# Ordering of Activation and DVE accesses to shared PSUM banks in the gated delta-rule heads

A Trainium2 kernel in raw Bass, reviewed for correctness before it was run.

## The reference

~~~python
import math
import jax, jax.numpy as jnp
from jax import lax
import numpy as np
D_MODEL = 1024
BATCH = 1
SEQ = 512
DEPTH = 2
CHUNK = 64
N_A = DEPTH - DEPTH // 2
N_B = DEPTH // 2
EPS = 1e-6
DN_HEADS = 8
DN_HEAD_DIM = 128
DN_W = DN_HEADS * DN_HEAD_DIM
DN_CONV = 4
SW_Q_HEADS = 16
SW_KV_HEADS = 2
SW_HEAD_DIM = 64
SW_W = SW_Q_HEADS * SW_HEAD_DIM
SW_KV_W = SW_KV_HEADS * SW_HEAD_DIM
WINDOW = 128
WINDOW_CHUNKS = WINDOW // CHUNK
MEM_LEN = 256
MEM_HEADS = 4
MEM_HEAD_DIM = 128
MEM_W = MEM_HEADS * MEM_HEAD_DIM
D_FF = -(-8 * D_MODEL // (3 * 256)) * 256
A_IN = 4 * DN_W + 2 * DN_HEADS + MEM_W
A_OUT = DN_W + MEM_W
B_IN = SW_W + MEM_W
B_OUT = SW_W + MEM_W
kernel_name = 'yoco_gated_deltanet_swa_sink_alibi_memory'
def rms_norm(x, g):
    xf = x.astype(jnp.float32)
    y = xf * lax.rsqrt(jnp.mean(xf * xf, axis=-1, keepdims=True) + EPS)
    return (y * g.astype(jnp.float32)).astype(x.dtype)
def l2_norm(x):
    xf = x.astype(jnp.float32)
    return xf * lax.rsqrt(jnp.sum(xf * xf, axis=-1, keepdims=True) + EPS)
def alibi_slopes(n):
    return jnp.exp2(-8.0 * jnp.arange(1, n + 1, dtype=jnp.float32) / n)
def causal_depthwise_conv(x, w):
    k = w.shape[0]
    return lax.conv_general_dilated(
        x, w[:, None, :].astype(x.dtype), window_strides=(1,), padding=[(k - 1, 0)],
        dimension_numbers=('NWC', 'WIO', 'NWC'), feature_group_count=x.shape[-1])
def gated_delta_rule(q, k, v, g, beta):
    f32 = jnp.float32
    B, S, H, Dk = q.shape
    Dv = v.shape[-1]
    N = S // CHUNK
    def to_chunks(t):
        return t.astype(f32).reshape(B, N, CHUNK, H, -1).transpose(0, 3, 1, 2, 4)
    q, k, v = to_chunks(q), to_chunks(k), to_chunks(v)
    g = g.astype(f32).reshape(B, N, CHUNK, H).transpose(0, 3, 1, 2)
    beta = beta.astype(f32).reshape(B, N, CHUNK, H).transpose(0, 3, 1, 2)
    g = jnp.cumsum(g, axis=-1)
    idx = jnp.arange(CHUNK)
    tril = idx[:, None] >= idx[None, :]
    strict = idx[:, None] > idx[None, :]
    decay = jnp.exp(jnp.where(tril, g[..., :, None] - g[..., None, :], -jnp.inf))
    k_beta = k * beta[..., None]
    v_beta = v * beta[..., None]
    m = jnp.where(strict, jnp.einsum('bhncd,bhnsd->bhncs', k_beta, k) * decay, 0.0)
    eye = jnp.eye(CHUNK, dtype=f32)
    t_inv = lax.linalg.triangular_solve(eye + m, jnp.broadcast_to(eye, m.shape), left_side=True,
                                        lower=True, unit_diagonal=True)
    u = t_inv @ v_beta
    w = t_inv @ (k_beta * jnp.exp(g)[..., None])
    attn_intra = jnp.where(tril, jnp.einsum('bhncd,bhnsd->bhncs', q, k) * decay, 0.0)
    q_dec = q * jnp.exp(g)[..., None]
    k_dec = k * jnp.exp(g[..., -1:] - g)[..., None]
    g_last = jnp.exp(g[..., -1])
    def step(state, inp):
        qd, kd, u_c, w_c, a_c, gl = inp
        v_new = u_c - jnp.einsum('bhcd,bhde->bhce', w_c, state)
        o = jnp.einsum('bhcd,bhde->bhce', qd, state) + jnp.einsum('bhcs,bhse->bhce', a_c, v_new)
        state = state * gl[..., None, None] + jnp.einsum('bhcd,bhce->bhde', kd, v_new)
        return state, o
    xs = tuple(jnp.moveaxis(t, 2, 0) for t in (q_dec, k_dec, u, w, attn_intra, g_last))
    _, o = lax.scan(step, jnp.zeros((B, H, Dk, Dv), f32), xs)
    return o.transpose(1, 0, 3, 2, 4).reshape(B, S, H, Dv)
def memory_attention(mq, mem_n, w_mem_kv, q_norm, k_norm):
    B, S, _ = mq.shape
    M = mem_n.shape[1]
    kv = mem_n @ w_mem_kv
    mk, mv = jnp.split(kv, 2, axis=-1)
    q = rms_norm(mq.reshape(B, S, MEM_HEADS, MEM_HEAD_DIM), q_norm)
    k = rms_norm(mk.reshape(B, M, MEM_HEADS, MEM_HEAD_DIM), k_norm)
    v = mv.reshape(B, M, MEM_HEADS, MEM_HEAD_DIM)
    s = jnp.einsum('bshd,bmhd->bhsm', q, k).astype(jnp.float32) * (MEM_HEAD_DIM ** -0.5)
    p = jax.nn.softmax(s, axis=-1).astype(v.dtype)
    o = jnp.einsum('bhsm,bmhd->bshd', p, v)
    return o.reshape(B, S, MEM_W)
def sliding_window_attention(q, k, v, sinks):
    f32 = jnp.float32
    B, S, Hq, Dh = q.shape
    Hkv = k.shape[2]
    G = Hq // Hkv
    N = S // CHUNK
    W = WINDOW_CHUNKS
    L = W * CHUNK
    qb = q.reshape(B, N, CHUNK, Hkv, G, Dh)
    pad = [(0, 0), ((W - 1) * CHUNK, 0), (0, 0), (0, 0)]
    kc = jnp.pad(k, pad).reshape(B, N + W - 1, CHUNK, Hkv, Dh)
    vc = jnp.pad(v, pad).reshape(B, N + W - 1, CHUNK, Hkv, Dh)
    kb = jnp.concatenate([kc[:, j:j + N] for j in range(W)], axis=2)
    vb = jnp.concatenate([vc[:, j:j + N] for j in range(W)], axis=2)
    qi = jnp.arange(CHUNK)
    kl = jnp.arange(L)
    dist = jnp.abs(qi[:, None] + (W - 1) * CHUNK - kl[None, :]).astype(f32)
    valid = (jnp.arange(N)[:, None] - (W - 1) + kl[None, :] // CHUNK) >= 0
    slopes = alibi_slopes(Hq).reshape(Hkv, G)
    s = jnp.einsum('bnqkgd,bnlkd->bnkgql', qb, kb).astype(f32) * (Dh ** -0.5)
    s = s - slopes[:, :, None, None] * dist
    s = jnp.where(valid[None, :, None, None, None, :], s, -jnp.inf)
    sink = sinks.astype(f32).reshape(Hkv, G)[None, None, :, :, None, None]
    mx = jnp.maximum(jnp.max(s, axis=-1, keepdims=True), sink)
    p = jnp.exp(s - mx)
    p = p / (jnp.sum(p, axis=-1, keepdims=True) + jnp.exp(sink - mx))
    o = jnp.einsum('bnkgql,bnlkd->bnqkgd', p.astype(vb.dtype), vb)
    return o.reshape(B, S, Hq * Dh)
def swiglu(h, w_gate_up, w_down):
    gate, up = jnp.split(h @ w_gate_up, 2, axis=-1)
    return (jax.nn.silu(gate) * up) @ w_down
def mixer_a(x, mem_n, norm, w_in, conv_w, a_log, dt_bias, out_norm, w_out,
            w_mem_kv, mq_norm, mk_norm):
    B, S, _ = x.shape
    h = rms_norm(x, norm)
    proj = h @ w_in
    qkv, z, b, a, mq = jnp.split(
        proj, [3 * DN_W, 4 * DN_W, 4 * DN_W + DN_HEADS, 4 * DN_W + 2 * DN_HEADS], axis=-1)
    qkv = jax.nn.silu(causal_depthwise_conv(qkv, conv_w))
    q, k, v = jnp.split(qkv, 3, axis=-1)
    q = l2_norm(q.reshape(B, S, DN_HEADS, DN_HEAD_DIM)) * (DN_HEAD_DIM ** -0.5)
    k = l2_norm(k.reshape(B, S, DN_HEADS, DN_HEAD_DIM))
    v = v.reshape(B, S, DN_HEADS, DN_HEAD_DIM)
    beta = jax.nn.sigmoid(b.astype(jnp.float32))
    g = -jnp.exp(a_log.astype(jnp.float32)) * jax.nn.softplus(
        a.astype(jnp.float32) + dt_bias.astype(jnp.float32))
    o = gated_delta_rule(q, k, v, g, beta)
    o = rms_norm(o, out_norm) * jax.nn.silu(z.reshape(B, S, DN_HEADS, DN_HEAD_DIM).astype(jnp.float32))
    o = o.reshape(B, S, DN_W).astype(x.dtype)
    m = memory_attention(mq, mem_n, w_mem_kv, mq_norm, mk_norm)
    return jnp.concatenate([o, m], axis=-1) @ w_out
def mixer_b(x, shared_k, shared_v, mem_n, norm, w_in, q_norm, sinks, w_out,
            w_mem_kv, mq_norm, mk_norm):
    B, S, _ = x.shape
    h = rms_norm(x, norm)
    q, mq = jnp.split(h @ w_in, [SW_W], axis=-1)
    q = rms_norm(q.reshape(B, S, SW_Q_HEADS, SW_HEAD_DIM), q_norm)
    o = sliding_window_attention(q, shared_k, shared_v, sinks)
    m = memory_attention(mq, mem_n, w_mem_kv, mq_norm, mk_norm)
    return jnp.concatenate([o, m], axis=-1) @ w_out
def shared_kv(x, kv_norm, w_kv, k_norm):
    B, S, _ = x.shape
    k, v = jnp.split(rms_norm(x, kv_norm) @ w_kv, 2, axis=-1)
    k = rms_norm(k.reshape(B, S, SW_KV_HEADS, SW_HEAD_DIM), k_norm)
    v = v.reshape(B, S, SW_KV_HEADS, SW_HEAD_DIM)
    return k, v
def setup_inputs(seed: int = 0) -> dict:
    key = jax.random.key(seed)
    ks = iter(jax.random.split(key, 32))
    f32 = jnp.float32
    def nrm(shape, scale):
        return jax.random.normal(next(ks), shape, f32) * scale
    def gain(shape):
        return 1.0 + 0.02 * jax.random.normal(next(ks), shape, f32)
    x = nrm((BATCH, SEQ, D_MODEL), 1.0)
    mem = nrm((BATCH, MEM_LEN, D_MODEL), 1.0)
    a_norm = gain((N_A, D_MODEL))
    a_w_in = nrm((N_A, D_MODEL, A_IN), D_MODEL ** -0.5)
    a_conv = nrm((N_A, DN_CONV, 3 * DN_W), DN_CONV ** -0.5)
    a_A_log = jnp.log(jax.random.uniform(next(ks), (N_A, DN_HEADS), f32, 1.0, 16.0))
    dt = jnp.exp(jax.random.uniform(next(ks), (N_A, DN_HEADS), f32,
                                    math.log(1e-3), math.log(1e-1)))
    a_dt_bias = dt + jnp.log(-jnp.expm1(-dt))
    a_out_norm = gain((N_A, DN_HEAD_DIM))
    a_w_out = nrm((N_A, A_OUT, D_MODEL), A_OUT ** -0.5)
    kv_norm = gain((D_MODEL,))
    w_kv = nrm((D_MODEL, 2 * SW_KV_W), D_MODEL ** -0.5)
    k_norm = gain((SW_HEAD_DIM,))
    b_norm = gain((N_B, D_MODEL))
    b_w_in = nrm((N_B, D_MODEL, B_IN), D_MODEL ** -0.5)
    b_q_norm = gain((N_B, SW_HEAD_DIM))
    b_sinks = nrm((N_B, SW_Q_HEADS), 0.5)
    b_w_out = nrm((N_B, B_OUT, D_MODEL), B_OUT ** -0.5)
    mem_norm = gain((DEPTH, D_MODEL))
    w_mem_kv = nrm((DEPTH, D_MODEL, 2 * MEM_W), D_MODEL ** -0.5)
    mem_q_norm = gain((DEPTH, MEM_HEAD_DIM))
    mem_k_norm = gain((DEPTH, MEM_HEAD_DIM))
    ffn_norm = gain((DEPTH, D_MODEL))
    w_gate_up = nrm((DEPTH, D_MODEL, 2 * D_FF), D_MODEL ** -0.5)
    w_down = nrm((DEPTH, D_FF, D_MODEL), D_FF ** -0.5)
    return dict(x=x, mem=mem, a_norm=a_norm, a_w_in=a_w_in, a_conv=a_conv, a_A_log=a_A_log,
                a_dt_bias=a_dt_bias, a_out_norm=a_out_norm, a_w_out=a_w_out, kv_norm=kv_norm,
                w_kv=w_kv, k_norm=k_norm, b_norm=b_norm, b_w_in=b_w_in, b_q_norm=b_q_norm,
                b_sinks=b_sinks, b_w_out=b_w_out, mem_norm=mem_norm, w_mem_kv=w_mem_kv,
                mem_q_norm=mem_q_norm, mem_k_norm=mem_k_norm, ffn_norm=ffn_norm,
                w_gate_up=w_gate_up, w_down=w_down)
def reference(x, mem, a_norm, a_w_in, a_conv, a_A_log, a_dt_bias, a_out_norm, a_w_out,
              kv_norm, w_kv, k_norm, b_norm, b_w_in, b_q_norm, b_sinks, b_w_out,
              mem_norm, w_mem_kv, mem_q_norm, mem_k_norm, ffn_norm, w_gate_up, w_down):
    shared_k = shared_v = None
    for i in range(DEPTH):
        mem_n = rms_norm(mem, mem_norm[i])
        if i < N_A:
            x = x + mixer_a(x, mem_n, a_norm[i], a_w_in[i], a_conv[i], a_A_log[i], a_dt_bias[i],
                            a_out_norm[i], a_w_out[i], w_mem_kv[i], mem_q_norm[i], mem_k_norm[i])
        else:
            j = i - N_A
            x = x + mixer_b(x, shared_k, shared_v, mem_n, b_norm[j], b_w_in[j], b_q_norm[j],
                            b_sinks[j], b_w_out[j], w_mem_kv[i], mem_q_norm[i], mem_k_norm[i])
        x = x + swiglu(rms_norm(x, ffn_norm[i]), w_gate_up[i], w_down[i])
        if i == N_A - 1:
            shared_k, shared_v = shared_kv(x, kv_norm, w_kv, k_norm)
    return x
_drawn_inputs = setup_inputs
def setup_inputs(seed=0):
    import zlib
    import numpy as np
    out = dict(_drawn_inputs(seed))
    spreads = {}
    factors = {'a_norm': 3.127,
     'a_out_norm': 5.144,
     'kv_norm': 8.0,
     'k_norm': 8.0,
     'b_norm': 8.0,
     'b_q_norm': 8.0,
     'b_sinks': 8.0,
     'mem_norm': 8.0,
     'mem_q_norm': 8.0,
     'mem_k_norm': 8.0,
     'ffn_norm': 2.828}
    for name, (base, spread) in spreads.items():
        noise = np.random.default_rng([zlib.crc32(name.encode()), seed]).standard_normal(out[name].shape)
        drawn = base * np.exp(spread * noise) if base else spread * noise
        out[name] = __import__('jax').numpy.asarray(drawn.astype(out[name].dtype))
    for name, factor in factors.items():
        out[name] = (out[name] * factor).astype(out[name].dtype)
    return out
~~~

## The kernel before

This version failed with a data race:

~~~text
PsumBankConflict: PSUM bank conflict (core 0): Activation READ(bank) and the earlier DVE READ(bank) both use PSUM bank 3, partitions 0-31, and nothing orders them: the earlier instruction is DVE instruction #99 and engine Activation is only synchronized with DVE instructions through #98. Two engines may not access one 2048-byte PSUM bank within the same 32-partition quadrant at the same time, reads included and whether or not their bytes overlap (here partitions 0-127 on DVE and 0-127 on Activation): the bank is one single-ported RAM per partition and the hardware does not arbitrate. On trn2 the NEFF runs to completion and NRT reports TRAINIUM_NC_ERROR_TYPE_PSUM_COLLISION (NRT_EXEC_COMPLETED_WITH_ERR, code 1004), a colliding read can return corrupted data and a colliding Activation or DVE write is mostly dropped; measured for every pairing of a PE write, an Activation read or write and a DVE read or write in one block, clean across quadrants and across banks. Order the two with a semaphore wait, or put them on different banks. (neuron-cc's scheduler fences such pairs, in a pass concourse does not run; Tile serializes the accesses to each PSUM bank.)
Prior Instruction I-11539 : DVE TensorTensor wait:S[mt_done]>=1 out=[dt.float32@bank_set+2560:[[4096, 128], [1, 512]]] in=[dt.float32@bank_set+1536:[[4096, 128], [1, 512]], dt.float32@sq_c_set+640:[[1536, 128], [0, 4], [1, 128]]] op=AluOpType.mult  update:S[z_pre]++1
[cut]
~~~

Parts that the change does not touch are left out, as marked.

~~~python
import math
from contextlib import ExitStack
import numpy as np
import concourse.bass as bass
from concourse import mybir
F32 = mybir.dt.float32
F32R = mybir.dt.float32r
ALU = mybir.AluOpType
ACT = mybir.ActivationFunctionType
AX = mybir.AxisListType
P = 128
D_MODEL = 1024
SEQ = 512
MEM_LEN = 256
DN_HEADS = 8
DN_W = DN_HEADS * P
MEM_HEADS = 4
MEM_W = MEM_HEADS * P
SW_HEADS = 16
SW_DIM = 64
SW_KV = 2
D_FF = -(-8 * D_MODEL // (3 * 256)) * 256
EPS = 1e-6
KT = D_MODEL // P
NT = SEQ // P
MT_ = MEM_LEN // P
CAT = (DN_W + MEM_W) // P
HALF = D_FF // P // 2
WIN = 3 * SW_DIM
LEVELS = 7
QPB = P // SW_DIM
# ... lines 32 to 41 left out
N_BLOCKS, N_TILES = _b, _n
LAST = _order[-1][0]
OUT_SUB = (CAT // 2, CAT // 2)
DOWN_SUB = ((HALF + 1) // 2, HALF // 2)
RING = 4
# ... lines 47 to 52 left out
COLS = {}
# ... lines 54 to 61 left out
N_COLS = _c
(IDENT, ONES, ONES64, TRIU, NEG_LOWER, LEVEL0) = range(6)
N_SQ = 6 + LEVELS - 1
# ... lines 65 to 84 left out
KR, KS, KRS = 14, 18, 15
(CQ, CK, CV, SZ, QN, KN, TT, ZZ, AT, MM, PM, DD, EG, VB, KBG, KDEC, E0, E1, EC) = range(19)
WS = 19
def yoco_kernel(nc, x, mem, w_stream, w_out, w_down, w_ba, cols_in, squares_in, dist_in, out):
    with ExitStack() as ctx:
        def sb(name, shape, dt=F32):
            return ctx.enter_context(nc.sbuf_tensor(name, shape, dt))
        def sem(name):
            return ctx.enter_context(nc.semaphore(name))
# ... lines 94 to 107 left out
        bank = ctx.enter_context(nc.psum_tensor("bank", [P, 8, 512], F32))
        class S:
# ... lines 110 to 179 left out
            at_done = sem("at_done")
            mt_done = sem("mt_done")
            z_pre = sem("z_pre")
            z_done = sem("z_done")
            t_tr = sem("t_tr")
# ... lines 185 to 194 left out
            s_done = sem("s_done")
            o_done = sem("o_done")
            osq = sem("osq")
            oss = sem("oss")
            o_ln = sem("o_ln")
# ... lines 200 to 293 left out
        STORES = ((0, KT // 2), (KT // 2, KT - 1), (KT - 1, KT))
        D = [2, 3, 4, 5, 6, 7]
        MEM_ORDER = [*range(0, KT, 2), *range(1, KT, 2)]
# ... lines 297 to 306 left out
        V_T, PT_OWN, PT_PREV, R_T, SQ_T, KN_T, V_F = 11, (12, 13), (14, 15), 16, 15, 5, 6
# ... lines 308 to 311 left out
        H_AT = (0, KT)
        H_NEXT = {"out0": 0, "down01": 0, "out1": KT}
# ... lines 314 to 424 left out
        def _(pe):
# ... lines 426 to 513 left out
            def delta(h, fill):
# ... lines 515 to 581 left out
                for t in range(NT):
# ... lines 583 to 606 left out
                    mm = nc.tensor.matmul(o_acc, ws[:, E0, t * P:(t + 1) * P], tt(AT, t), start=(t == 0), stop=True)
                mm.then_inc(S.o_done, 1)
                fill(30, 32)
                pe.wait_ge(S.osq, h + 1)
                nc.tensor.matmul(psum(D[2]), sq(ONES), w(E1), start=True, stop=True).then_inc(S.oss, 1)
            proj_dn(0, 0)
# ... lines 613 to 874 left out
        def _(act):
# ... lines 876 to 888 left out
            act.wait_ge(S.mem_loaded, 16)
            act.wait_ge(S.cols_loaded, 16)
            def rows(first, t):
                return ws[:, first + 2 * t:first + 2 * t + 2, :].rearrange("p a c -> p (a c)")
            for t in range(MT_):
                if t == 1:
                    act.wait_ge(S.mem_rest_loaded, 16)
                a(rows(12, t), rows(8, t), ACT.Square, accum_out=st[:, t:t + 1]).then_inc(S.m_sq, 1)
            act.wait_ge(S.m_sq, MT_)
            a(st[:, 6:8], st[:, 0:2], ACT.Ln, scale=1.0 / D_MODEL, bias=col("eps")).then_inc(S.m_ln, 1)
            act.wait_ge(S.m_ln, 1)
            a(st[:, 6:8], st[:, 6:8], ACT.Exp, scale=-0.5).then_inc(S.m_rstd, 1)
            act.wait_ge(S.m_rstd, 1)
            for t in range(MT_):
                a(rows(8, t), rows(8, t), ACT.Copy, scale=st[:, 6 + t:7 + t]).then_inc(S.m_scaled, 1)
            upper(0, 0)
            upper(0, 1)
            def mem_upper(layer):
                own = slice(MEM_LEN * layer, MEM_LEN * (layer + 1))
                for i, k in enumerate(MEM_ORDER):
                    act.wait_ge(S.m_tr, 2 * (k // 2) + 2)
                    if due(KT * layer + i - 3):
                        act.wait_ge(S.m_evac_lo, KT * layer + i - 3)
                    a(act_hi[:, KT + k, own], mem_ps(k), ACT.Copy, scale=col(f"mem{layer}", k)).then_inc(S.m_evac_hi, 1)
            mem_upper(0)
            def key_rstd(head):
                act.wait_ge(S.mk_ss, head + 1)
                if due(head):
                    act.wait_ge(S.mk_done, head)
                a(w(KRS)[:, 0:MEM_LEN], psum(D[4], MEM_LEN), ACT.Ln, scale=1.0 / P, bias=col("eps")).then_inc(S.mk_ln, 1)
                act.wait_ge(S.mk_ln, head + 1)
                a(w(KRS)[:, 0:MEM_LEN], w(KRS)[:, 0:MEM_LEN], ACT.Exp, scale=-0.5).then_inc(S.mk_rstd, 1)
            def mem_keys(layer):
                for j in range(MEM_HEADS):
                    c = BLOCK0[f"mem{layer}"] + 2 * j
                    head = j + MEM_HEADS * layer
                    upper(0, c + 2)
                    if j > 0:
                        key_rstd(head - 1)
                    upper(0, c + 3)
                    if head == 0:
                        mem_upper(1)
                    act.wait_ge(S.acc_free, TILE0[f"mem{layer}"] + 2 * j + 2)
                    if due(head):
                        act.wait_ge(S.mk_ss, head)
                    a(w(KS)[:, 0:MEM_LEN], w(KR)[:, 0:MEM_LEN], ACT.Square).then_inc(S.mk_sq, 1)
                key_rstd(MEM_HEADS * (layer + 1) - 1)
            mem_keys(0)
            act.wait_ge(S.x_loaded, 16)
            act.wait_ge(S.m_tr, KT)
            for t in range(NT):
                if due(t - 1):
                    act.wait_ge(S.x_sq, t - 1)
                a(rows(8, t % 2), rows(0, t), ACT.Square, accum_out=st[:, 2 + t:3 + t]).then_inc(S.x_sq, 1)
            act.wait_ge(S.x_sq, NT)
            a(st[:, 8:12], st[:, 2:6], ACT.Ln, scale=1.0 / D_MODEL, bias=col("eps")).then_inc(S.x_ln, 1)
            act.wait_ge(S.x_ln, 1)
            a(st[:, 8:12], st[:, 8:12], ACT.Exp, scale=-0.5).then_inc(S.x_rstd, 1)
            act.wait_ge(S.x_rstd, 1)
            act.wait_ge(S.x_raw_tr, KT)
            for t in range(NT):
                a(rows(0, t), rows(0, t), ACT.Copy, scale=st[:, 8 + t:9 + t]).then_inc(S.x_scaled, 1)
            act.wait_ge(S.ba_loaded, 16)
            a(ba_w[:, 0, :], w(E0)[:, 0:KT * 16], ACT.Copy).then_inc(S.ba_hi, 1)
            mem_keys(1)
            for k in range(KT):
                act.wait_ge(S.x_tr, k + 1)
                a(act_hi[:, k, :], psum(D[k % 4]), ACT.Copy, scale=col("a_norm", k)).then_inc(S.x_evac_hi, 1)
            def conv_tile(h, j):
                c = BLOCK0["dn"] + j
                upper(h, c + 2)
                if j < 3:
                    at_once(act)
                    act.wait_ge(S.block_used, 4 * h + c + 1)
                    nc.scalar.activation(w(CQ + j), psum(j % 2), ACT.Copy,
                                         scale=conv_w(h, j, 3)).then_inc(S.cv_tap, 1)
            act.wait_ge(S.ba_mm, 1)
            ba_ps = bank[:, D[0], 0:NT * 16].rearrange("p (t c) -> p c t", t=NT)
            a(dn(TMP1), ba_ps[:, 0:DN_HEADS, :], ACT.Exp, scale=-1.0).then_inc(S.ba_act, 1)
            a(st[:, 16:24], cols[:, COLS["a_log"]:COLS["a_log"] + DN_HEADS], ACT.Exp).then_inc(S.ba_act, 1)
            act.wait_ge(S.ba_dve, 2)
            a(dn(GL), dn(GL), ACT.Exp, scale=-1.0).then_inc(S.ba_act, 1)
            act.wait_ge(S.ba_act, 3)
            a(dn(GL), dn(GL), ACT.Ln, bias=sq_c[:, ONES, 0:1]).then_inc(S.ba_act, 1)
            conv_tile(0, 0)
            act.wait_ge(S.ba_dve, 7)
            a(dn_s[:, GL, :], bank[:, D[2], 0:32], ACT.Exp).then_inc(S.ba_act, 1)
            a(dn(EDEC), dn(TMP1), ACT.Exp).then_inc(S.ba_act, 1)
            a(dn(TMP2), dn(GCUM), ACT.Exp).then_inc(S.ba_act, 1)
            def silu_qk(h):
                act.wait_ge(S.acc_free, TILE0["dn"] + 4 * h + 2)
                a(ws[:, CQ:CK + 1, :], ws[:, CQ:CK + 1, :], ACT.Silu).then_inc(S.c_ready, 1)
            def silu_v(h):
                act.wait_ge(S.acc_free, TILE0["dn"] + 4 * h + 3)
                a(w(CV), w(CV), ACT.Silu).then_inc(S.c_ready, 1)
            def square_k(h):
                act.wait_ge(S.c_ready, 2 * h + 1)
                if due(h):
                    act.wait_ge(S.tz_mm, 12 * h)
                a(w(PM), w(CK), ACT.Square).then_inc(S.sq_done, 1)
            def square_q(h):
                if due(h):
                    act.wait_ge(S.o_done, h)
                a(w(E0), w(CQ), ACT.Square).then_inc(S.sq_done, 1)
            def rr_k(h):
                act.wait_ge(S.ss_done, 2 * h + 1)
                a(w(PM), psum(D[1]), ACT.Ln, bias=col("eps")).then_inc(S.rr_ln, 1)
                act.wait_ge(S.rr_ln, 2 * h + 1)
                a(psum(D[1]), w(PM), ACT.Exp, scale=-0.5).then_inc(S.rr_done, 1)
            def o_upper(h):
                at_once(act)
                act.wait_ge(S.o_t2, h + 1)
                a(act_hi[:, h + KT, :], w(SZ), ACT.Copy).then_inc(S.o_hi, 1)
            def delta(h, fill, following):
                act.wait_ge(S.gb_done, 2 * h + 1)
                a(w(EG), psum(D[2]), ACT.Exp).then_inc(S.eg_done, 1)
                act.wait_ge(S.ss_done, 2 * h + 2)
                a(w(E0), psum(D[0]), ACT.Ln, bias=col("eps")).then_inc(S.rr_ln, 1)
                at_once(act)
                act.wait_ge(S.dm_pre, h + 1)
                for t in range(NT):
                    nc.scalar.activation(tt(DD, t), tt(DD, t), ACT.Exp, bias=dn(TMP1)[:, h, t:t + 1]
                                         ).then_inc(S.dm_done, 1)
                act.wait_ge(S.rr_ln, 2 * h + 2)
                a(psum(D[0]), w(E0), ACT.Exp, scale=-0.5, bias=col("ln_q")).then_inc(S.rr_done, 1)
                act.wait_ge(S.mt_done, h + 1)
                a(w(MM), psum(D[1]), ACT.Copy).then_inc(S.t_done, 1)
                fill(0)
                act.wait_ge(S.t_tr, h + 1)
                a(w(TT), psum(D[2]), ACT.Copy).then_inc(S.t_done, 1)
                if due(h):
                    o_upper(h - 1)
                fill(1)
                act.wait_ge(S.acc_free, TILE0["dn"] + 4 * h + 4)
                if due(h):
                    act.wait_ge(S.o_lo, h)
                a(w(SZ), w(EC), ACT.Silu).then_inc(S.sz_done, 1)
                fill(2)
                if following:
                    silu_qk(h + 1)
                if following:
                    square_k(h + 1)
                fill(3)
                if following:
                    silu_v(h + 1)
                act.preload_act_table_set("natural_log_exp_and_others")
                act.wait_ge(S.o_done, h + 1)
                a(w(E1), psum(D[5]), ACT.Square).then_inc(S.osq, 1)
                if following:
                    square_q(h + 1)
                    rr_k(h + 1)
                act.wait_ge(S.oss, h + 1)
                a(w(E1), psum(D[2]), ACT.Ln, scale=1.0 / P, bias=col("eps")).then_inc(S.o_ln, 1)
                act.wait_ge(S.o_ln, h + 1)
                a(w(E1), w(E1), ACT.Exp, scale=-0.5).then_inc(S.o_rstd, 1)
            conv_tile(0, 1)
            a(act_hi[:, 16:18, :].rearrange("p a (b c) -> p (a b) c", c=P),
              cols[:, COLS["pick"]:COLS["pick"] + DN_HEADS].unsqueeze(2).to_broadcast([P, DN_HEADS, P]),
              ACT.Copy).then_inc(S.pick_done, 1)
            conv_tile(0, 2)
            act.wait_ge(S.rw_mm, 1)
            a(act_hi[:, 18, :], psum(D[3]), ACT.Copy).then_inc(S.rw_hi, 1)
            conv_tile(0, 3)
            silu_qk(0)
            silu_v(0)
            act.preload_act_table_set("natural_log_exp_and_others")
            square_k(0)
            square_q(0)
            rr_k(0)
            turns(act, DN_HEADS - 1, lambda h: delta(h, lambda j: conv_tile(h + 1, j), True))
            def mem_square(layer, j):
                act.wait_ge(S.acc_free, TILE0[f"mq{layer}"] + j + 1)
                if due(layer * MEM_HEADS + j):
                    act.wait_ge(S.mq_n, layer * MEM_HEADS + j)
                a(w(2), w(j % 2), ACT.Square).then_inc(S.mq_sq, 1)
            def beside_last(j):
                if j == 0:
                    upper(0, BLOCK0["mq0"] + 2)
                if j == 3:
                    upper(0, BLOCK0["mq0"] + 3)
                    mem_square(0, 0)
            delta(DN_HEADS - 1, beside_last, False)
            def mem_attention(layer):
                c = BLOCK0[f"mq{layer}"]
                def square(j):
                    mem_square(layer, j)
                def rstd_q(j):
                    u = layer * MEM_HEADS + j
                    act.wait_ge(S.mq_ss, u + 1)
                    a(w(2), psum(D[0]), ACT.Ln, scale=1.0 / P, bias=col("eps")).then_inc(S.mq_ln, 1)
                    act.wait_ge(S.mq_ln, u + 1)
                    a(w(2), w(2), ACT.Exp, scale=-0.5, bias=col("ln_q")).then_inc(S.mq_rstd, 1)
                rstd_q(0)
                if layer == 0:
                    o_upper(DN_HEADS - 1)
                square(1)
                for j in range(MEM_HEADS):
                    u = layer * MEM_HEADS + j
                    if j + 1 < MEM_HEADS:
                        rstd_q(j + 1)
                    act.wait_ge(S.mq_max, 2 * u + 2)
                    if due(u):
                        act.wait_ge(S.mq_tr, u)
                    if due(u):
                        act.wait_ge(S.mq_p, u)
                    for t in range(NT):
                        a(mq_p_of(t), bank[:, D[2] + t // 2, (t % 2) * MEM_LEN:(t % 2 + 1) * MEM_LEN], ACT.Exp, bias=st[:, 28 + t:29 + t], accum_out=st[:, 32 + t:33 + t]).then_inc(S.mq_exp, 1)
                    if j + 2 < MEM_HEADS:
                        upper(0, c + j + 4)
                    elif j + 1 < MEM_HEADS:
                        upper(0, c + j + 4)
                        upper(0, c + j + 5)
                    else:
                        upper(0, c + j + 5)
                    act.wait_ge(S.mq_tr, u + 1)
                    if due(u):
                        act.wait_ge(S.mq_o, u)
                    a(w(6), psum(D[4]), ACT.Copy).then_inc(S.mq_pt, 1)
                    if j + 2 < MEM_HEADS:
                        square(j + 2)
                    act.wait_ge(S.mq_o, u + 1)
                    a(act_hi[:, cat_tile(layer, KT + j), :], psum(D[1]), ACT.Copy).then_inc(S.mq_hi, 1)
            mem_attention(0)
            def residual(name, gain, r, last):
                def body(i):
                    for j in range(2):
                        k = 2 * i + j
                        if name.startswith("out") and isinstance(i, int) and i == 0:
                            if j == 1:
                                upper(i, BLOCK0[name] + 5)
                        else:
                            upper(i, BLOCK0[name] + 2 * j + 2)
                            upper(i, BLOCK0[name] + 2 * j + 3)
                        if name == LAST and k > 0:
                            result_out(k - 1)
                        if last:
                            continue
                        act.wait_ge(S.acc_free, TILE0[name] + k + 1)
                        q = KT * r + k
                        if due(q - 1):
                            act.wait_ge(S.r_acc, q - 1)
                        a(w(13 + j), xT[:, k, :], ACT.Square).then_inc(S.r_sq, 1)
                        at_once(act)
                        nc.scalar.activation(act_hi[:, H_NEXT[name] + k, :], xT[:, k, :], ACT.Copy,
                                             scale=gain(k)).then_inc(S.r_hi, 1)
                if name != LAST:
                    turns(act, KT // 2, body)
                    return
                for i in range(KT // 2):
                    body(i)
                result_out(KT - 1)
# ... lines 1140 to 1239 left out
        def _(dve):
            V = nc.vector
# ... lines 1242 to 1286 left out
                cp(xT[:, k, :], psum(D[k % 4])).then_inc(S.x_raw_copied, 1)
            dve.wait_ge(S.ba_hi, 1)
            sub(ba_w[:, 1, :], w(E0)[:, 0:KT * 16], ba_w[:, 0, :].bitcast(F32)).then_inc(S.ba_split, 1)
            mem_kv(1)
            for k in range(KT):
                dve.wait_ge(S.x_evac_hi, k + 1)
                stt(act_lo[:, k, :], psum(D[k % 4]), col("a_norm", k), hi(k), ALU.mult, ALU.subtract).then_inc(S.x_evac_lo, 1)
            def conv_tile(h, j):
                if j < 3:
                    for d in range(1, 4):
                        conv_tap(h, j, d)
                else:
                    dve.wait_ge(S.block_used, 4 * h + BLOCK0["dn"] + 4)
                    if due(h):
                        dve.wait_ge(S.sz_done, h)
                    cp(w(EC), psum(1)).then_inc(S.acc_free, 1)
            def conv_tap(h, j, d):
                if d == 1:
                    dve.wait_ge(S.cv_tap, 3 * h + j + 1)
                else:
                    dve.wait_ge(S.cv_conv, 6 * h + 2 * j + d - 1)
                stt(w(CQ + j)[:, d:], psum(j % 2)[:, 0:SEQ - d], conv_w(h, j, 3 - d), w(CQ + j)[:, d:],
                    ALU.mult, ALU.add).then_inc(S.cv_conv if d < 3 else S.acc_free, 1)
            def over_t(name):
                return cols[:, COLS[name]:COLS[name] + DN_HEADS].unsqueeze(2).to_broadcast([P, DN_HEADS, NT])
            ba_ps = bank[:, D[0], 0:NT * 16].rearrange("p (t c) -> p c t", t=NT)
            dve.wait_ge(S.ba_raw, 1)
            cp(ws[0:16, E1, :], bank[0:16, D[3], :]).then_inc(S.ba_copied, 1)
            dve.wait_ge(S.ba_act, 1)
            V.tensor_tensor(dn(TMP2), ba_ps[:, DN_HEADS:, :], over_t("dt"), ALU.add).then_inc(S.ba_dve, 1)
            dve.wait_ge(S.ba_dve, 1)
            stt(dn(GL), dn(TMP2), -1.0, dn(TMP2), ALU.mult, ALU.max).then_inc(S.ba_dve, 1)
            V.tensor_scalar(dn(TMP1), dn(TMP1), 1.0, None, ALU.add).then_inc(S.ba_dve, 1)
            dve.wait_ge(S.ba_dve, 3)
            V.reciprocal(dn(BETA), dn(TMP1)).then_inc(S.ba_dve, 1)
            dve.wait_ge(S.ba_act, 4)
            stt(dn(TMP2), dn(TMP2), 0.0, dn(GL), ALU.max, ALU.add).then_inc(S.ba_dve, 1)
            dve.wait_ge(S.ba_dve, 5)
            stt(dn(GG), dn(TMP2), -1.0, st[:, 16:24].unsqueeze(2).to_broadcast([P, DN_HEADS, NT]),
                ALU.mult, ALU.mult).then_inc(S.ba_g, 1)
            V.memset(w(KBG), 0.0).then_inc(S.rw_cols, 1)
            dve.wait_ge(S.rw_cols, 1)
            dve.wait_ge(S.ba_g, 1)
            for half, source in enumerate((GG, BETA)):
                for part in range(2):
                    cp(row_cols(half)[:, :, 32 * part:32 * part + DN_HEADS],
                       dn(source).rearrange("p h t -> p t h")).then_inc(S.rw_cols, 1)
            conv_tile(0, 0)
            dve.wait_ge(S.ba_cum, 1)
            cp(dn_s[:, GCUM, :], bank[:, D[1], 0:32]).then_inc(S.ba_dve, 1)
            dve.wait_ge(S.ba_dve, 6)
            sub(dn_s[:, TMP1, :], bank[:, D[2], 0:32], dn_s[:, GCUM, :]).then_inc(S.ba_dve, 1)
            dve.wait_ge(S.ba_act, 7)
            stt(dn(NBEG), dn(BETA), -1.0, dn(TMP2), ALU.mult, ALU.mult).then_inc(S.ba_dve, 1)
            V.tensor_scalar(dn(TMP1), dn(GCUM), -1.0, None, ALU.mult).then_inc(S.ba_dve, 1)
            dve.wait_ge(S.ba_dve, 9)
            def normed_k(h):
                dve.wait_ge(S.rr_done, 2 * h + 1)
                mul(w(KN), w(CK), psum(D[1])).then_inc(S.kn_done, 1)
            def o_finish(h):
                dve.wait_ge(S.o_rstd, h + 1)
                dve.wait_ge(S.o_t1, h + 1)
                mul(w(SZ), w(SZ), w(E1)).then_inc(S.o_t2, 1)
            def delta(h, fill, following=True):
                dve.wait_ge(S.gb_done, 2 * h + 2)
                dve.wait_ge(S.kn_done, h + 1)
                mul(w(PM), w(KN), psum(D[3])).then_inc(S.kb_done, 1)
                dve.wait_ge(S.eg_done, h + 1)
                V.tensor_tensor(w4(DD), psum4(D[2]), over_tiles(NEG_LOWER), ALU.add).then_inc(S.dm_pre, 1)
                if due(h):
                    o_finish(h - 1)
                dve.wait_ge(S.vtr_done, h + 1)
                mul(w4(VB), psum4(D[4]), dn_bcast(BETA, h)).then_inc(S.vb_done, 1)
                dve.wait_ge(S.dm_done, NT * h + NT)
                dve.wait_ge(S.gg_done, 2 * h + 1)
                mul(psum(D[1]), psum(D[1]), w(DD)).then_inc(S.mt_done, 1)
                dve.wait_ge(S.mt_done, h + 1)
                mul(psum4(D[3]), psum4(D[1]), over_tiles(LEVEL0)).then_inc(S.z_pre, 1)
                dve.wait_ge(S.z_pre, h + 1)
                sub(w4(ZZ), over_tiles(IDENT), psum4(D[3])).then_inc(S.z_done, 1)
                dve.wait_ge(S.rr_done, 2 * h + 2)
                mul(w(QN), w(CQ), psum(D[0])).then_inc(S.qn_done, 1)
                dve.wait_ge(S.ktr_done, h + 1)
                mul(w4(KBG), psum4(D[5]), dn_bcast(NBEG, h)).then_inc(S.kbg_done, 1)
                mul(w4(KDEC), psum4(D[5]), dn_bcast(EDEC, h)).then_inc(S.kdec_done, 1)
                fill(0, 1)
                for k in range(1, LEVELS):
                    n = 12 * h + 2 * (k - 1)
                    for g in range(2):
                        dve.wait_ge(S.p_mm, n + g + 1)
                        own = slice(SEQ // 2 * g, SEQ // 2 * (g + 1))
                        mul(w(PM)[:, own].rearrange("p (t c) -> p t c", c=P),
                            bank[:, D[3 - g], 0:SEQ // 2].rearrange("p (t c) -> p t c", c=P),
                            sq_c[:, LEVEL0 + k:LEVEL0 + k + 1, :].to_broadcast([P, NT // 2, P])).then_inc(S.p_done, 1)
                    for g in range(2):
                        dve.wait_ge(S.tz_mm, n + g + 1)
                        own = slice(SEQ // 2 * g, SEQ // 2 * (g + 1))
                        if k < LEVELS - 1:
                            both = ws[:, TT:ZZ + 1, own]
                            sub(both, both, bank[:, D[4 + g], :].rearrange("p (a c) -> p a c", a=2)
                                ).then_inc(S.tz_done, 1)
                        else:
                            sub(w(ZZ)[:, own], w(ZZ)[:, own], bank[:, D[4 + g], SEQ // 2:]).then_inc(S.tz_done, 1)
                    if k <= 2:
                        fill(0, k + 1)
                    elif k <= 5:
                        fill(1, k - 2)
                dve.wait_ge(S.gg_done, 2 * h + 2)
                mul(w(AT), psum(D[0]), w(DD)).then_inc(S.at_done, 1)
                dve.wait_ge(S.nw_mm, h + 1)
                cp(w(MM), psum(D[2])).then_inc(S.nw_done, 1)
                for t in range(NT):
                    dve.wait_ge(S.v_mm, NT * h + t + 1)
                    cp(tt(E0, t), bank[:, D[3], 0:P]).then_inc(S.v_done, 1)
                    if t == NT - 1:
                        break
                    fill(2, t + 1)
                    dve.wait_ge(S.s_mm, 3 * h + t + 1)
                    if t == 0:
                        cp(state[:], bank[:, D[4], 0:P]).then_inc(S.s_done, 1)
                    else:
                        dve.wait_ge(S.s_done, 3 * h + t)
                        stt(state[:], state[:], dn(GL)[:, h, t:t + 1], bank[:, D[4], 0:P], ALU.mult, ALU.add
                            ).then_inc(S.s_done, 1)
                fill(3)
                dve.wait_ge(S.o_done, h + 1)
                dve.wait_ge(S.sz_done, h + 1)
                stt(w(SZ), psum(D[5]), col("out_norm"), w(SZ), ALU.mult, ALU.mult).then_inc(S.o_t1, 1)
                if following:
                    normed_k(h + 1)
            conv_tile(0, 1)
            conv_tile(0, 2)
            dve.wait_ge(S.rw_hi, 1)
            for half in range(2):
                part = slice(P // 2 * half + 32, P // 2 * (half + 1))
                sub(act_hi[part, 18, :], bank[part, D[3], :], act_hi[part, 18, :].bitcast(F32)).then_inc(S.rw_done, 1)
            conv_tile(0, 3)
            normed_k(0)
            turns(dve, DN_HEADS - 1, lambda h: delta(h, lambda j, d=None: conv_tap(h + 1, j, d) if d else
                                                     conv_tile(h + 1, j)))
            def mem_raw(layer, j):
                dve.wait_ge(S.block_used, BLOCK0[f"mq{layer}"] + j + 1)
                if due(layer * MEM_HEADS + j - 1):
                    dve.wait_ge(S.mq_n, layer * MEM_HEADS + j - 1)
                if layer == 0:
                    cp(w(j % 2), psum(j % 2)).then_inc(S.acc_free, 1)
                else:
                    mul(w(j % 2), psum(j % 2), w(R_T)).then_inc(S.acc_free, 1)
            def mem_attention(layer):
                def normed(j):
                    u = layer * MEM_HEADS + j
                    dve.wait_ge(S.mq_rstd, u + 1)
                    if u == 0:
                        dve.wait_ge(S.o_t2, DN_HEADS)
                    if due(u):
                        dve.wait_ge(S.mq_sc, u)
                    dve.wait_ge(S.acc_free, TILE0[f"mq{layer}"] + j + 1)
                    stt(w(EG), w(j % 2), col(f"mq{layer}"), w(2), ALU.mult, ALU.mult).then_inc(S.mq_n, 1)
                normed(0)
                mem_raw(layer, 1)
                for j in range(MEM_HEADS):
                    u = layer * MEM_HEADS + j
                    dve.wait_ge(S.mq_sc, u + 1)
                    if due(2 * u):
                        dve.wait_ge(S.mq_max, 2 * u)
                    V.tensor_reduce(st[:, 24:28], bank[:, D[2]:D[2] + 2, :].rearrange("p a (b c) -> p (a b) c", b=2),
                                    AX.X, ALU.max).then_inc(S.mq_max, 1)
                    dve.wait_ge(S.mq_max, 2 * u + 1)
                    V.tensor_scalar(st[:, 28:32], st[:, 24:28], -1.0, None, ALU.mult).then_inc(S.mq_max, 1)
                    if j + 1 < MEM_HEADS:
                        normed(j + 1)
                    dve.wait_ge(S.mq_exp, NT * (u + 1))
                    V.reciprocal(st[:, 32:36], st[:, 32:36]).then_inc(S.mq_rcp, 1)
                    dve.wait_ge(S.mq_rcp, u + 1)
                    p4 = ws[:, 4:6, :].rearrange("p a (b c) -> p (a b) c", b=2)
                    mul(p4, p4, st[:, 32:36].unsqueeze(2).to_broadcast([P, NT, MEM_LEN])).then_inc(S.mq_p, 1)
                    dve.wait_ge(S.mq_tr, u + 1)
                    if due(u):
                        dve.wait_ge(S.mq_o, u)
                    cp(w(7), psum(D[5])).then_inc(S.mq_pt, 1)
                    if j + 2 < MEM_HEADS:
                        mem_raw(layer, j + 2)
                    dve.wait_ge(S.mq_hi, u + 1)
                    tile_ = cat_tile(layer, KT + j)
                    sub(act_lo[:, tile_, :], psum(D[1]), hi(tile_)).then_inc(S.mq_lo, 1)
            delta(DN_HEADS - 1, lambda j, d=None: mem_raw(0, 0) if (j, d) == (0, 1) else None, False)
            o_finish(DN_HEADS - 1)
            mem_attention(0)
            def residual(name, gain, r, last):
                def body(i):
                    for j in range(2):
                        k = 2 * i + j
                        dve.wait_ge(S.block_used, 4 * i + BLOCK0[name] + 2 * j + 2)
                        V.tensor_tensor(xT[:, k, :], xT[:, k, :], psum(j), ALU.add
                                        ).then_inc(S.acc_free, 1)
                        if last:
                            continue
                        q = KT * r + k
                        dve.wait_ge(S.r_sq, q + 1)
                        if due(q):
                            dve.wait_ge(S.r_acc, q)
                        if isinstance(k, int) and k == 0:
                            if due(r):
                                dve.wait_ge(S.r_ss, r)
                            cp(w(SQ_T), w(13 + j)).then_inc(S.r_acc, 1)
                        else:
                            V.tensor_tensor(w(SQ_T), w(SQ_T), w(13 + j), ALU.add).then_inc(S.r_acc, 1)
                        dve.wait_ge(S.r_hi, q + 1)
                        stt(act_lo[:, H_NEXT[name] + k, :], xT[:, k, :], gain(k), hi(H_NEXT[name] + k),
                            ALU.mult, ALU.subtract).then_inc(S.r_lo, 1)
                turns(dve, KT // 2, body)
            def ffn(layer):
                for half in range(2):
                    c = BLOCK0[f"up{layer}{half}"]
                    def pair(it, j):
                        f = HALF * (2 * layer + half) + 2 * it + j
                        dve.wait_ge(S.block_used, 4 * it + c + 2 * j + 1)
                        dve.wait_ge(S.r_done, 2 * layer + 1)
                        if due(f - 1):
                            dve.wait_ge(S.f_silu, f - 1)
                        mul(w(j % 2), psum(0), w(R_T)).then_inc(S.acc_free, 1)
                        dve.wait_ge(S.block_used, 4 * it + c + 2 * j + 2)
                        mul(w(4 + j % 2), psum(1), w(R_T)).then_inc(S.acc_free, 1)
                        dve.wait_ge(S.f_silu, f + 1)
                        dve.wait_ge(S.acc_free, 4 * it + TILE0[f"up{layer}{half}"] + 2 * j + 2)
                        if due(f - 1):
                            dve.wait_ge(S.f_lo, f - 1)
                        mul(w(6 + j % 2), w(4 + j % 2), w(2 + j % 2)).then_inc(S.f_hid, 1)
                        dve.wait_ge(S.f_hi, f + 1)
                        tile_ = hid_tile(layer, it, j)
                        sub(act_lo[:, tile_, :], w(6 + j % 2), hi(tile_)).then_inc(S.f_lo, 1)
                    def body(it):
                        pair(it, 0)
                        pair(it, 1)
                    turns(dve, 4, body)
                    for j in range(8, HALF):
                        pair(0, j)
                    nxt = None if half == 0 or layer == 1 else (lambda k: col_k("kv_norm", k))
                    residual(f"down{layer}{half}", nxt, 1, nxt is None)
            residual("out0", lambda k: col_k("ffn0", k), 0, False)
            ffn(0)
            V.memset(kwin[:, :, 0:SW_DIM], 0.0).then_inc(S.kv_done, 1)
            for k in range(KT):
                dve.wait_ge(S.b_hi, k + 1)
                stt(act_lo[:, KT + k, :], xT[:, k, :], col("b_norm", k), hi(KT + k), ALU.mult, ALU.subtract
                    ).then_inc(S.b_lo, 1)
            dve.wait_ge(S.r_done, 2)
            dve.wait_ge(S.block_used, BLOCK0["kv"] + 1)
            mul(w(2), psum(0), w(R_T)).then_inc(S.acc_free, 1)
            dve.wait_ge(S.block_used, BLOCK0["kv"] + 2)
            mul(w(V_F), psum(1), w(R_T)).then_inc(S.acc_free, 1)
# ... lines 1538 to 1610 left out
def kernel(x, mem, a_norm, a_w_in, a_conv, a_A_log, a_dt_bias, a_out_norm, a_w_out, kv_norm, w_kv, k_norm, b_norm,
# ... lines 1612 to 1653 left out
    args = [nc.dram_tensor(n, a_.shape, F32, kind="ExternalInput").ap() for n, a_ in arrays.items()]
    out = nc.dram_tensor("out", (SEQ, D_MODEL), F32, kind="ExternalOutput").ap()
# ... lines 1656 to 1659 left out
~~~

## The change

The delta-rule head shares its six working PSUM banks between PE, Activation and DVE, and two engines must not touch one bank at the same time, even when both only read. The change orders two places in a head where Activation and DVE both read a finished result. Activation copies the masked matrix out of `D[1]` only after DVE's `z_pre` multiply has read it. DVE applies the output gain to `D[5]` only after Activation has squared that bank.

~~~diff
--- before.py
+++ after.py
@@ -1010,9 +1010,9 @@
                     nc.scalar.activation(tt(DD, t), tt(DD, t), ACT.Exp, bias=dn(TMP1)[:, h, t:t + 1]
                                          ).then_inc(S.dm_done, 1)
                 act.wait_ge(S.rr_ln, 2 * h + 2)
                 a(psum(D[0]), w(E0), ACT.Exp, scale=-0.5, bias=col("ln_q")).then_inc(S.rr_done, 1)
-                act.wait_ge(S.mt_done, h + 1)
+                act.wait_ge(S.z_pre, h + 1)
                 a(w(MM), psum(D[1]), ACT.Copy).then_inc(S.t_done, 1)
                 fill(0)
                 act.wait_ge(S.t_tr, h + 1)
                 a(w(TT), psum(D[2]), ACT.Copy).then_inc(S.t_done, 1)
@@ -1408,9 +1408,9 @@
                         dve.wait_ge(S.s_done, 3 * h + t)
                         stt(state[:], state[:], dn(GL)[:, h, t:t + 1], bank[:, D[4], 0:P], ALU.mult, ALU.add
                             ).then_inc(S.s_done, 1)
                 fill(3)
-                dve.wait_ge(S.o_done, h + 1)
+                dve.wait_ge(S.osq, h + 1)
                 dve.wait_ge(S.sz_done, h + 1)
                 stt(w(SZ), psum(D[5]), col("out_norm"), w(SZ), ALU.mult, ALU.mult).then_inc(S.o_t1, 1)
                 if following:
                     normed_k(h + 1)
~~~

## The check

The check is the build for the chip, then a run in the instruction-level simulator with its race detector on. The run must end, and the outputs must be finite and agree with the reference within bounds. The ways it can end:

A. it passes
B. a data race: two accesses to the same memory (SBUF, PSUM or DRAM) that nothing orders, a PSUM bank conflict among them
C. a semaphore race: a wait that different increments can meet, or an increment or clear that is not ordered with a wait and can change what the wait sees
D. deadlock or hang: instructions wait on each other for ever, whether the build finds the cycle, the simulator stops, or the run times out
E. NaN or inf turns up in an output or on the way
F. wrong values: finite, but they differ from the reference by more than the check allows
G. a read of memory that was never written or still holds another tile's data, or an access out of bounds
H. the build refuses the kernel: no space, an operand or instruction that the hardware rules do not allow, or a check of the builder such as low-precision accumulation
I. the chip stops the program with an error

## The review, before the run

**First edited site, bank 3 (`D[1]`).** From Activation's `rr_k` on, the users in one head run in this order:
- Activation `rr_k` reads and writes the bank.
- DVE `normed_k` reads it after `rr_done`.
- PE writes the product, announced by `gg_done`.
- DVE runs `mul(psum(D[1]), psum(D[1]), w(DD))`, which increments `mt_done`.
- DVE runs `mul(psum4(D[3]), psum4(D[1]), ...)`, which increments `z_pre`.
- Activation runs `a(w(MM), psum(D[1]), ACT.Copy)`.

The report named the last two. Activation now waits for `z_pre >= h + 1`. `z_pre` rises once per head, as `mt_done` does, so the threshold is right for h = 0..7. DVE itself waits for `mt_done >= h + 1` before that multiply, so dropping Activation's own `mt_done` wait loses no ordering. The next `sub(w4(ZZ), ...)` reads only `D[3]`.

**Second edited site, bank 7 (`D[5]`).** Activation squares `psum(D[5])` after `o_done` and increments `osq`. DVE's `stt(w(SZ), psum(D[5]), ...)` now waits for `osq >= h + 1`, so the reads are serial. PE's write still reaches DVE through Activation's `o_done` wait. Only Activation raises `osq`, once per head, and PE already waits on the same count.

**Deadlock, `z_pre`.** DVE's last waits before `z_pre` are for `dm_done`, `gg_done` and its own `mt_done`. Activation issues all four `dm_done` increments before the new wait. DVE's wait for `rr_done >= 2h + 2` comes after `z_pre`, and Activation issues that too before waiting. There is no cycle.

**Deadlock, `osq`.** Before `osq(h)`, Activation needs, among others, `acc_free` for the next head's q, k and v tiles, plus `o_done`.
- DVE finishes those tiles in `fill(0, 1..3)`, `fill(1, 1..3)` and `fill(2, 1..3)`, and copies the gate tile in `fill(3)`. All of this precedes the edited wait.
- The copy in `fill(3)` needs `sz_done >= h + 1`, which Activation issues earlier.
- PE's visible tail is `o_done`, `fill(30, 32)`, then the `osq` wait. None of these lines names `o_t1`.
- For the last head, `mem_square(0, 0)` needs the tile that DVE releases at `fill(0, 1)`.

**Other banks in a head.**
- `D[0]`: Activation's Exp precedes DVE's read through `rr_done`; the later `AT` read follows `gg_done`.
- `D[2]`: Activation's EG read precedes DVE's DD read through `eg_done`. The `TT` copy follows `t_tr`. The `nw` and `oss` uses go through PE.
- `D[3]` and `D[4]`: only DVE reads them here.
- Banks 0 and 1: DVE's taps wait for `cv_tap`; the j = 3 tile is read by DVE alone.

**Memory attention.**
- Activation's Exp on `D[2]` and `D[3]` waits for `mq_max >= 2u + 2`, after the reduce.
- The transposed copies use `D[4]` on Activation and `D[5]` on DVE.
- The `D[1]` low half waits for `mq_hi`.
- No remaining pair is visible.

**SBUF reuse.** `E1` is read by DVE only after `o_rstd`. `SZ` is still guarded by `sz_done`. The `MM` copy still signals `t_done`. Delaying either instruction removes no wait on a later reuse.

**Operands and numerics.** Shapes, dtypes, PSUM inputs per DVE instruction and arithmetic are unchanged. The earlier version had already built and run into the first head.

**Least trusted place.** The sliding-window attention, final output transposes and much of PE's code are left out. Normalisation, softmax and evacuation there may again split one bank between Activation and DVE. The earlier run stopped before reaching them, so that report says nothing about their bank use. The Trainium skill's PSUM page says read against read collides over a whole bank and quadrant, so disjoint columns would not help. Against this, the second edit fixes a pair that was not reported, which suggests a wider search.

Chances: A 0.65, B 0.24, C 0.02, D 0.03, E 0.01, F 0.03, G 0.01, H 0.01, I 0.00.

Forecast: A

## The result

The version failed with a data race.

~~~text
RaceCondition: Single-core race (core 0)
WRITE(ws) without proper synchronization with prior op READ(ws) which is DVE instruction #101, but this WRITE is only synchronized with DVE instructions through #99.
Prior Instruction I-11543 : DVE TensorTensor wait:S[rr_done]>=2 out=[dt.float32@ws_set+2048:[[9728, 128], [1, 512]]] in=[dt.float32@ws_set:[[9728, 128], [1, 512]], dt.float32@bank_set+1024:[[4096, 128], [1, 512]]] op=AluOpType.mult  update:S[qn_done]++1
Current Instruction I-9347 : ACT Activation wait:S[block_used]>=21 out=[dt.float32@ws_set:[[9728, 128], [1, 512]]] in=[dt.float32@bank_set:[[4096, 128], [1, 512]], 0, dt.float32@cols_set+78:[[218, 128], [1, 1]], 0] func=ActivationFunctionType.Copy  update:S[cv_tap]++1
~~~

## The repair

A later version passed the same check. Against the failing version:

~~~diff
--- before.py
+++ after.py
@@ -954,18 +954,20 @@
             for k in range(KT):
                 act.wait_ge(S.x_tr, k + 1)
                 a(act_hi[:, k, :], psum(D[k % 4]), ACT.Copy, scale=col("a_norm", k)).then_inc(S.x_evac_hi, 1)
             def conv_tile(h, j):
                 c = BLOCK0["dn"] + j
                 upper(h, c + 2)
                 if j < 3:
                     at_once(act)
                     act.wait_ge(S.block_used, 4 * h + c + 1)
+                    if j == 0 and due(h):
+                        act.wait_ge(S.qn_done, h)
                     nc.scalar.activation(w(CQ + j), psum(j % 2), ACT.Copy,
                                          scale=conv_w(h, j, 3)).then_inc(S.cv_tap, 1)
             act.wait_ge(S.ba_mm, 1)
             ba_ps = bank[:, D[0], 0:NT * 16].rearrange("p (t c) -> p c t", t=NT)
             a(dn(TMP1), ba_ps[:, 0:DN_HEADS, :], ACT.Exp, scale=-1.0).then_inc(S.ba_act, 1)
             a(st[:, 16:24], cols[:, COLS["a_log"]:COLS["a_log"] + DN_HEADS], ACT.Exp).then_inc(S.ba_act, 1)
             act.wait_ge(S.ba_dve, 2)
             a(dn(GL), dn(GL), ACT.Exp, scale=-1.0).then_inc(S.ba_act, 1)
             act.wait_ge(S.ba_act, 3)
@@ -1423,18 +1425,20 @@
             conv_tile(0, 3)
             normed_k(0)
             turns(dve, DN_HEADS - 1, lambda h: delta(h, lambda j, d=None: conv_tap(h + 1, j, d) if d else
                                                      conv_tile(h + 1, j)))
             def mem_raw(layer, j):
                 dve.wait_ge(S.block_used, BLOCK0[f"mq{layer}"] + j + 1)
                 if due(layer * MEM_HEADS + j - 1):
                     dve.wait_ge(S.mq_n, layer * MEM_HEADS + j - 1)
                 if layer == 0:
+                    if j == 0:
+                        dve.wait_ge(S.qn_done, DN_HEADS)
                     cp(w(j % 2), psum(j % 2)).then_inc(S.acc_free, 1)
                 else:
                     mul(w(j % 2), psum(j % 2), w(R_T)).then_inc(S.acc_free, 1)
             def mem_attention(layer):
                 def normed(j):
                     u = layer * MEM_HEADS + j
                     dve.wait_ge(S.mq_rstd, u + 1)
                     if u == 0:
                         dve.wait_ge(S.o_t2, DN_HEADS)
~~~

## Which parts matter

Each of these was run through the same check:

- only the part of the repair at lines 963 to 963 (from `nc.scalar.activation(w(CQ + j), psum(j % 2), ACT.Copy,`) of the failing version: failed with a data race, as before
- only the part of the repair at lines 1432 to 1432 (from `cp(w(j % 2), psum(j % 2)).then_inc(S.acc_free, 1)`) of the failing version: failed with a data race, as before

## Why

The failure lies in SBUF, not in the two PSUM banks that the change orders. Tile `CQ` is read late in one head and rewritten early for the next, and nothing orders the two.

**The reader.** The prior instruction writes `ws_set+2048`, which is tile 4 (`QN`). It reads `ws_set`, which is tile 0 (`CQ`), and `bank_set+1024`, which is bank 2 (`D[0]`). That is `mul(w(QN), w(CQ), psum(D[0])).then_inc(S.qn_done, 1)`. Its wait `rr_done>=2` equals `2 * h + 2` for h = 0.

**The writer.** The current instruction copies bank 0 into tile 0 and updates `cv_tap`. That is `conv_tile` with j = 0. After head 0's read, the first such call is Activation's `fill(0)` in `delta(0, ...)`, which is `conv_tile(1, 0)`. Its wait `block_used>=21` equals `4 * h + c + 1` with h = 1 if `BLOCK0["dn"]` is 16; that constant is left out above.

**The counts.** The earlier report numbered the `z_pre` multiply DVE #99. In DVE code order the subtraction into `ZZ` follows as #100 and the `QN` multiply as #101. Activation now waits for `z_pre`, so it is synchronised through #99, as the message says. It then copies `MM`, enters `fill(0)` and overwrites `CQ`. It already issued `rr_done` before waiting, so nothing visible holds it until #101 has read. The tool confirms that neither `block_used` nor the left-out `upper` supplies that order.

The version before the change had the same gap, with Activation synchronised only through #98. Its run stopped at the bank conflict. The `z_pre` edit orders the pair first reported but falls two DVE instructions short of this reader.

**The repair.** `act.wait_ge(S.qn_done, h)` in `conv_tile` makes the write of head h's `CQ` wait until head h - 1's query multiply has finished. `qn_done` rises once per head, so `conv_tile(1, 0)` waits for 1. This is a real ordering. DVE's later `conv_tap` writes inherit it through `cv_tap`.

That part alone still failed with a data race. The last head runs no following `conv_tile`. Instead DVE's `fill(0, 1)` calls `mem_raw(0, 0)`, and `cp(w(j % 2), psum(j % 2))` overwrites tile 0 after DVE's own `QN` multiply of head 7. The second part waits there for `qn_done >= DN_HEADS`. Only the `QN` multiply raises `qn_done` in the code shown, so the wait can add order only with that multiply or earlier DVE work. Its read of `CQ` is the evident partner. The message of that run is not printed, so this is inference from the code.

The second part alone also failed, as expected, because it leaves the first site untouched. Both parts are needed.

The change's own edits, `z_pre` and `osq`, remain in the passing version. The `z_pre` wait answers the first report. Whether the `osq` wait is needed was not run.

## On a chip

The first site could do harm: the architecture page of the Trainium skill says engines run in parallel and are ordered only by semaphores, so Activation could put head 1's first tap into `CQ` while DVE still reads head 0's query, giving finite wrong values. Whether `block_used` in practice comes late enough to hide it is not shown. At the second site reader and writer are both on DVE with two multiplies between them; the skill's VectorE page measures stale data between DVE instructions only for read-after-write, where one intervening operation removed it, so nothing shown says that this site would go wrong on a chip.

## The review in hindsight

The review handled both edited banks correctly, and the reported bank conflict did not return. The step that fell short is "Delaying either instruction removes no wait on a later reuse." The sentence is true, but it asks only whether the edits loosen something. Resting the SBUF check on it assumes that the old waits already covered every reuse, although the earlier run had stopped inside the first head.

The list under "SBUF reuse" covers `E1`, `SZ` and `MM`, but not `CQ`, `CK` and `CV`, which `fill` rewrites for the next head while the current one is in progress. Under "Banks 0 and 1" it followed the sources of `conv_tile` but not its destination `w(CQ + j)`.

The needed fact was in its own deadlock paragraph: "DVE's wait for `rr_done >= 2h + 2` comes after `z_pre`". The instruction behind that wait is the one that reads `w(CQ)`, so Activation's passing `z_pre` cannot prove that the read is done. No Activation line printed before the review waits on `qn_done`. Any remaining source of order had to lie in left-out code, such as that behind `upper`, `at_once` and `block_used`, which should have been recorded as open.

"Least trusted place" pointed to omitted stages, while the gap lay directly after the edited wait.

## What to carry to other kernels

When a change fixes one reported race, remember that the run stopped there: check the instructions after the new wait as if none had been checked. Number the other engine's instructions, note the last one that the wait proves finished, and compare it with the last reader of every tile about to be overwritten. In a loop that prepares the next trip early, do this for each carried tile, and again for the last trip, where a different writer may take over the tile.
